# A change to a kernel

A Trainium2 kernel in Tile. Each change is traced through the code before it is run; then its result is given, and at the end why.

## The inputs

From the reference program:

~~~python
D_MODEL = 1024
BATCH = 1
SEQ = 512
DEPTH = 2
DEC_BATCH = 8
DEC_SEQ = 4
PAST_LEN = 2048
PAGE_SIZE = 128
D_S5 = D_MODEL // 2
S5_GROUP = 16
S5_GROUPS = D_S5 // S5_GROUP
S5_STATE = 64
D_NSA = D_MODEL // 2
HEAD_DIM = 64
N_HEADS = D_NSA // HEAD_DIM
N_KV = 2
GROUP_SIZE = N_HEADS // N_KV
BLOCK = 64
N_SELECT = 16
WINDOW = 512
QUERY_BLOCK = 64
ROT_DIM = HEAD_DIM // 4
ROT_HALF = ROT_DIM // 2
ROPE_THETA = 500000.0
RMS_EPS = 1e-6
NEG_INF = -1e30
FORCED_SCORE = 1e4
KV_W = N_KV * HEAD_DIM
IN_SIZES = (D_S5, D_S5, D_NSA, 6 * KV_W, 3 * N_HEADS, D_NSA, 2 * D_MODEL)
N_IN = 2 * D_S5 + 2 * D_NSA + 6 * KV_W + 3 * N_HEADS + 2 * D_MODEL
kernel_name = 'hybrid_s5_nsa_adaln_step'
~~~

The reference program's inputs, by name, type and shape:

~~~text
x_prompt: float32 [1, 512, 1024]
x_sample: float32 [8, 4, 1024]
c_prompt: float32 [1, 1024]
c_sample: float32 [8, 1024]
cache_kv: float32 [160, 2, 128, 4, 2, 64]
page_table: int32 [8, 16]
state_win: float32 [8, 2, 512, 2, 2, 64]
state_ssm: float32 [8, 2, 2, 32, 64]
ada_w: float32 [2, 1024, 3072]
ada_b: float32 [2, 3072]
norm_g: float32 [2, 1024]
w_in: float32 [2, 1024, 4888]
s5_a_re: float32 [2, 32, 64]
s5_a_im: float32 [2, 32, 64]
s5_log_dt: float32 [2, 32]
s5_b_re: float32 [2, 32, 64, 16]
s5_b_im: float32 [2, 32, 64, 16]
s5_c_re: float32 [2, 32, 16, 64]
s5_c_im: float32 [2, 32, 16, 64]
s5_d: float32 [2, 32, 16]
s5_glu_w: float32 [2, 512, 512]
s5_glu_b: float32 [2, 512]
cmp_pe: float32 [2, 2, 64, 64]
cmp_w1: float32 [2, 2, 4096, 64]
cmp_w2: float32 [2, 2, 64, 64]
w_s5_out: float32 [2, 512, 1024]
w_nsa_out: float32 [2, 512, 1024]
w_o: float32 [2, 1024, 1024]
final_g: float32 [1024]
~~~

## The kernel

This version passes the check below. Parts that the changes do not touch are left out, as marked.

~~~python
import math
from contextlib import ExitStack, nullcontext
import numpy as np
import concourse.bass as bass
import concourse.tile as tile
from concourse import mybir
from concourse.bass import ds
from concourse._compat import with_exitstack
F32 = mybir.dt.float32
F32R = mybir.dt.float32r
BF16 = mybir.dt.bfloat16
I32 = mybir.dt.int32
AF = mybir.ActivationFunctionType
ALU = mybir.AluOpType
AX = mybir.AxisListType
PSUM = bass.MemoryType.PSUM
DRAM = bass.MemoryType.DRAM
P = 128
D = 1024
T = 512
NS = 32
N = T + NS
DEPTH = 2
NB = 8
TS = 4
NPG = 16
HALVES = ((0, 256), (256, 544))
NEG = -1e30
EPS = 1e-6
MAGIC = 12582912.0
TWO_PI = 6.283185
# ... lines 32 to 35 left out
GELU_C = math.sqrt(2.0 / math.pi)
class _Mem:
    def __init__(self, nc, n):
        self.nc, self.base = nc, -(-nc.sbuf_base // 32) * 32
        nc.alloc_sbuf_tensor("arena", [P, n], F32)
        self.holes, self.n, self.placed, self.origin = [(0, n)], n, {}, {}
    def at(self, o, n, dt):
        if (o, n, dt) not in self.placed:
            self.placed[o, n, dt] = self.nc.alloc_sbuf_tensor_at(
                f"m{len(self.placed)}", [P, n], dt, offset=self.base + 4 * o, align_bytes=4).ap()
            self.origin[self.placed[o, n, dt].tensor.name] = o
        return self.placed[o, n, dt]
    def fits(self, n, keep=0):
        n = -(-n // UNIT) * UNIT
        return any(s >= n for _, s in self.holes) and sum(s for _, s in self.holes) >= n + keep
    def get(self, n, top=False):
        n = -(-n // UNIT) * UNIT
        order = sorted(self.holes, key=lambda h: (h[1], h[0]))
        for o, s in order:
            if s >= n:
                self.holes.remove((o, s))
                at = o + s - n if top else o
                if s > n:
                    self.holes.append((o, s - n) if top else (o + n, s - n))
                return _Buf(self, at, n)
        raise MemoryError(f"{n} columns, holes {sorted(self.holes)}")
    def put(self, o, n):
        hs = sorted(self.holes + [(o, n)])
        out = [hs[0]]
        for a, s in hs[1:]:
            if out[-1][0] + out[-1][1] == a:
                out[-1] = (out[-1][0], out[-1][1] + s)
            else:
                out.append((a, s))
        self.holes = out
class _Buf:
    def __init__(self, mem, o, n):
        self.mem, self.o, self.n = mem, o, n
    def v(self, *dims, dt=F32, p=P, at=0):
        n = int(np.prod(dims))
        a = self.mem.at(self.o + at, n, dt)[0:p]
        if len(dims) == 1:
            return a
        names = "abcdef"[:len(dims)]
        return a.rearrange(f"p ({' '.join(names)}) -> p {' '.join(names)}", **dict(zip(names[1:], dims[1:])))
    def free(self):
        self.mem.put(self.o, self.n)
class _Clock:
    CELL = 16
    def __init__(self, mem):
        self.mem, self.free, self.cells, self.quads = mem, {"pe": 0.0}, {}, set(range(4))
        self.covered, self.table, self.ticks, self.pass0 = {}, None, {}, 0.0
# ... lines 88 to 102 left out
    def when(self, outs, ins=()):
        rs, wr = [self.span(x) for x in ins], [self.span(x) for x in outs]
        return max([x[0, c].max() for x, c in rs] + [x[:, c].max() for x, c in wr])
    def warm(self, t0):
        return self.ticks.get(int(t0 // TICK) - 1, 0) >= WARM
    def lags(self, now):
        k = int(now // TICK)
        left = ((k + 1) * TICK - now) * (2400 if self.warm(now) else 1200)
        c = self.ticks.get(k, 0)
        return c < WARM and c + left * LAG < WARM
# ... lines 113 to 121 left out
        data = max([x[0, c].max() for x, c in rs], default=0.0)
# ... lines 123 to 174 left out
    def __init__(self, sched, name, engine):
        self.sched, self.name, self.engine = sched, name, engine
    def __getattr__(self, op):
        f = getattr(self.engine, op)
        def call(*args, **kw):
            self.sched.note(self.name, op, args, kw)
            return f(*args, **kw)
        return call
class _Sched:
    def __init__(self, mem):
        self.now, self.threads, self.events, self.mem, self.clock = 0.0, [], {}, mem, _Clock(mem)
        self.ready = 0.0
    def spawn(self, gen, prio, name=""):
        self.threads.append([prio, self.now, gen, None, name])
        return self.threads[-1]
    def note(self, e, op, args, kw):
        end = self.clock.note(e, op, args, kw)
        self.ready = max(self.ready, end)
        return end
# ... lines 194 to 232 left out
def body(ctx: ExitStack, tc: tile.TileContext, A, O):
    nc = tc.nc
    mem = _Mem(nc, ARENA)
    S = _Sched(mem)
    pe, act, dve, pool, sp = (_Engine(S, n, e) for n, e in (
        ("pe", nc.tensor), ("act", nc.scalar), ("dve", nc.vector), ("pool", nc.gpsimd), ("sp", nc.sync)))
    const = ctx.enter_context(tc.tile_pool(name="const", bufs=1))
    dram = ctx.enter_context(tc.tile_pool(name="dram", bufs=1, space=DRAM))
    pp = ctx.enter_context(tc.tile_pool(name="pp", bufs=1, space=PSUM))
    uid = [0]
    def nm(s):
        uid[0] += 1
        return f"{s}_{uid[0]}"
    B = [pp.tile([P, 512], F32, name=f"bank{i}") for i in range(8)]
    def cload(key, shape, dt=F32):
        t = const.tile(shape, dt, name="c_" + key)
        sp.dma_start(t, A[key])
        return t
    cT_raw = cload("cT", [P, 8, 9])
    C = {}
    ones = const.tile([P, P], F32, name="ones")
    dve.memset(ones, 1.0)
    epsc = const.tile([P, 1], F32, name="epsc")
    dve.memset(epsc, EPS)
    rsc = const.tile([P, 6], F32, name="rsc")
    dve.memset(rsc, 1.0)
    scT = const.tile([P, 8, 32], F32, name="scT")
    cth = const.tile([P, 8, 9], F32, name="cth")
# ... lines 261 to 264 left out
    def consts(pack):
        keys = PACKS[pack]
        n = sum(int(np.prod(shape)) for _, shape in keys)
        tl, o = const.tile([P, n], BF16 if pack == "bf" else F32, name="c_" + pack), 0
        sp.dma_start(tl, A[pack])
        for key, shape in keys:
            m = int(np.prod(shape))
            C[key] = tl[:, o:o + m]
            if len(shape) > 1:
                C[key] = C[key].rearrange("p (a b) -> p a b", b=shape[1])
            o += m
    pt = const.tile([1, P], I32, name="pt")
    def t(lat=0.0):
        return ("t", lat)
    w_ = ("w",)
    def ev(*k):
        return ("ev", k)
    def done(*k):
        S.events[k] = S.ready
    def alloc(n, top=False, keep=0):
        while not mem.fits(n, keep):
            yield "mem", n, keep
        return mem.get(n, top)
    kept = []
    def store(dst, src, buf=None, then=None):
        def go():
            yield "for", [], [src]
            yield t(ST_LAT)
            sp.dma_start(dst, src)
            if buf:
                kept.remove(buf)
            if then:
                then()
        if buf:
            kept.append(buf)
        S.spawn(go(), 3, "store")
    class Ring:
        def __init__(self, k, n, top=False):
            b = mem.get(k * n, top)
            self.b, self.i = [_Buf(mem, b.o + i * n, n) for i in range(k)], 0
        def next(self):
            self.i += 1
            assert self.b[self.i % len(self.b)] not in kept
            return self.b[self.i % len(self.b)]
        def free(self):
            for b in self.b:
                b.free()
# ... lines 312 to 315 left out
    x_dram = dram.tile([P, 8, N], F32, name="x_mid")
    L = [dict() for _ in range(DEPTH)]
# ... lines 318 to 342 left out
    def known(n):
        while len(order) < n:
            k = next(plan, None)
            if k is None:
                break
            order.append(k)
        return min(n, len(order))
    ws = dict(dma=0, hi=0, lo=0, use=0, raw=[], w=[], sub=[])
    def w_dma(upto):
        while ws["dma"] < known(upto):
            k, l, i = order[ws["dma"]]
            raw = raws.next()
            sp.dma_start(raw.v(1024), A[k][l, i])
            ws["raw"].append(raw)
            ws["dma"] += 1
    def w_hi(upto):
        while ws["hi"] < known(upto):
            raw = ws["raw"][ws["hi"]]
            hi, lo = whis.next().v(1024, dt=F32R), raw.v(1024, dt=F32R)
            act.copy(hi, raw.v(1024))
            ws["w"].append([(hi[:, j * 512:(j + 1) * 512], lo[:, j * 512:(j + 1) * 512]) for j in range(2)])
            ws["sub"].append((lo, raw.v(1024), hi))
            ws["hi"] += 1
    def w_lo(upto):
        while ws["lo"] < known(upto):
            sub(*ws["sub"][ws["lo"]])
            ws["lo"] += 1
    def wnext(key):
        i = ws["use"]
        assert order[i] == key, (order[i], key)
        w_dma(i + 2)
        w_hi(i + 1)
        w_lo(i + 1)
        ws["use"] += 1
        return ws["w"][i]
    def wahead(step):
        if step == 0:
            w_hi(ws["use"] + 1)
            w_dma(ws["use"] + 2)
        else:
            w_lo(ws["use"] + 1)
    def tr(out, src, n=P):
        pe.transpose(out, src, C["ident"][0:n, 0:n])
    dbank = [0]
    def cols(x):
        return lambda k, a, b: x[:, k, a:b]
    def mm(w, off, nk, rh, rl, h, ahead=None, o=None, ks=None):
        a, b = HALVES[h]
        ahead = h == 0 and nk == 8 if ahead is None else ahead
        if o is None:
            dbank[0] ^= 1
            o = B[dbank[0]][:, 0:b - a]
        yield "for", [o], [w[off][0][:, 0:P], w[off][1][:, 0:P]]
        for k in ks or range(nk):
            hi, lo = w[off + k // 4]
            wh = hi[:, k % 4 * P:(k % 4 + 1) * P]
            wl = lo[:, k % 4 * P:(k % 4 + 1) * P]
            pe.matmul(o, wh, rh(k, a, b), start=(k == 0), stop=False)
            pe.matmul(o, wh, rl(k, a, b), start=False, stop=False)
            pe.matmul(o, wl, rh(k, a, b), start=False, stop=(k == nk - 1))
            if k % 2 == 1:
                yield t()
            if ahead and k in (WA0, WA1):
                wahead(int(k == WA1))
        return o
    def sub(dst_lo, src, hi):
        dve.tensor_tensor(dst_lo, src, hi.bitcast(F32), op=ALU.subtract)
    def split(dst_hi, dst_lo, src):
        act.copy(dst_hi, src)
        sub(dst_lo, src, dst_hi)
    lagged = []
    def split_lag(dst_hi, dst_lo, src):
        act.copy(dst_hi, src)
        unlag()
        lagged.append((dst_lo, src, dst_hi))
    def unlag():
        while lagged:
            sub(*lagged.pop())
    def modulation(parts, na, pace, banks, between=None):
        n = 256
        for l, part in parts:
            if part == 0:
                L[l]["mod"] = const.tile([P, 24, 9], F32, name=nm("mod"))
                L[l]["amul"] = const.tile([P, 8, 9], F32, name=nm("amul"))
        todo = [(l, part, k) for l, part in parts for k in range(8)]
        aw = []
        def load(i):
            l, part, k = todo[i]
            w, rows = aw[i % na], A["ada_w"][l, k * P:(k + 1) * P, :]
            if part < 2:
                sp.dma_start(w.v(2, 512), rows.rearrange("p (s c) -> p s c", c=D)[:, 0:2, 512 * part:512 * part + 512])
            else:
                sp.dma_start(w.v(1024), rows[:, 2 * D:3 * D])
# ... lines 436 to 443 left out
        for i, (l, part, k) in enumerate(todo):
# ... lines 445 to 459 left out
            for q_ in range(2):
                tr(ps[:, q_ * P:(q_ + 1) * P], e[:, q_ * P:(q_ + 1) * P])
            src = ps[:, 0:n].rearrange("p (q j b) -> p q j b", j=4, b=32)[:, :, :, 0:9]
            cuts = [(16, 0, 4)] if part == 2 else [(8 * s_ + 4 * part, 2 * s_, 2) for s_ in range(2)]
            for i0, j0, nj in cuts:
                dst = mod[:, i0:i0 + 2 * nj, :].rearrange("p (j q) b -> p q j b", q=2)
                bia = C["ada_b"][:, l, i0:i0 + 2 * nj].rearrange("p (j q) -> p q j", q=2)
                dve.tensor_tensor(dst, src[:, :, j0:j0 + nj, :], bia[:, :, :, None].to_broadcast([P, 2, nj, 9]), op=ALU.add)
            if part < 2:
                fs = slice(4 * part, 4 * part + 4)
# ... lines 470 to 479 left out
        ps = B[2 + h]
# ... lines 481 to 498 left out
    def rstd(l, acc, r, h):
        yield from rstd_of(acc, r, h)
        done("rstd", l, h)
    def square_acc(acc, x, k, a=0, b=N, sq=None):
        if k == 0:
            act.activation(acc[:, a:b], x[:, a:b], AF.Square)
        else:
            sq = misc.next().v(N) if sq is None else sq
            act.activation(sq[:, a:b], x[:, a:b], AF.Square)
            dve.tensor_tensor(acc[:, a:b], acc[:, a:b], sq[:, a:b], op=ALU.add)
    def modulate(l):
# ... lines 510 to 529 left out
        def tokens(k, a):
            tk = evr.next().v(256)
            dve.scalar_tensor_tensor(tk, xt(k)[:, a:a + 256], amul[:, k, 0:1], rstd[:, a:a + 256],
                                     op0=ALU.mult, op1=ALU.mult)
            act.activation(hh(k, a, a + 256), tk, AF.Identity, bias=mod[:, k, 0:1])
            prev.append((hl(k, a, a + 256), tk, mod[:, k, 0:1], hh(k, a, a + 256).bitcast(F32)))
            if len(prev) > 1:
                dve.scalar_tensor_tensor(*prev.pop(0), op0=ALU.add, op1=ALU.subtract)
        def samples(ks):
            sb = [P, 4, NB, TS]
            for k2 in range(ks.start, ks.stop, 2):
                xs = xb[k2 // 2].v(2, N)[:, :, T:N]
                if l:
                    pool.tensor_tensor(ts_[:, k2:k2 + 2], xs, rstd[:, None, T:N].to_broadcast([P, 2, NS]), op=ALU.mult)
                    xs = ts_[:, k2:k2 + 2]
                xs = xs.rearrange("p k (b t) -> p k b t", t=TS)
                pool.tensor_tensor(tv[:, k2:k2 + 2], xs, amul[:, k2:k2 + 2, 1:9][:, :, :, None].to_broadcast([P, 2, NB, TS]),
                                   op=ALU.mult)
            pool.tensor_tensor(tv[:, ks], tv[:, ks], mod[:, ks, 1:9][:, :, :, None].to_broadcast(sb), op=ALU.add)
        def sample_parts(ks):
            for k2 in range(ks.start, ks.stop):
                act.copy(hh(k2, T, N), ts_[:, k2])
                pool.tensor_tensor(hl(k2, T, N), ts_[:, k2], hh(k2, T, N).bitcast(F32), op=ALU.subtract)
        for half in range(2):
            if l == 0:
                ks = range(4 * half, 4 * half + 4)
                for k in ks:
                    dve.tensor_tensor(xt(k), xt(k), rstd, op=ALU.mult)
                yield t()
                w_hi(half + 1)
                w_lo(half + 1)
                yield ev("mod", l, half)
                mod, amul = q["mod"], q["amul"]
                for k in ks:
                    x_, tk = xt(k)[:, 0:T], misc.next().v(T)
                    act.activation(hh(k, 0, T), x_, AF.Identity, scale=amul[:, k, 0:1], bias=mod[:, k, 0:1])
# ... lines 566 to 569 left out
                dve.tensor_tensor(*prev.pop(0), op=ALU.subtract)
                done("hp", l, half)
                samples(slice(ks.start, ks.stop))
                sample_parts(ks)
            else:
                for part in range(2):
                    yield ev("mod", l, part)
                yield ev("rstd", l - 1, half)
                mod, amul = q["mod"], q["amul"]
                if half:
                    samples(slice(0, 4))
                    samples(slice(4, 8))
                for k in range(8):
                    tokens(k, 256 * half)
                    if k % 2:
                        yield t()
                dve.scalar_tensor_tensor(*prev.pop(0), op0=ALU.add, op1=ALU.subtract)
                if half:
                    sample_parts(range(8))
                done("hp", l, half)
        done("h", l)
        yield t()
# ... lines 592 to 596 left out
    def dense(l):
# ... lines 598 to 601 left out
        W = lambda i: wnext(("wblk", l, i))
        pend = []
        def flush():
            while pend:
                pend.pop(0)()
        def proj(i, evac, post=None):
            w = W(i)
            for h in range(2):
                ps = yield from mm(w, 0, 8, hh, hl, h)
                flush()
                evac(ps, h)
                if post:
                    pend.append(lambda h=h: post(h))
                yield t()
        def input_u(t_):
            ub = yield from alloc(640)
            ust = ub.v(8, 80)
            pool.memset(ust[:, 0:4, 0:8], 0.0)
            pool.memset(ust[:, 4:8, 72:80], 0.0)
            def evac(ps, h):
                act.copy(ust[:, ::-1, 8 + 32 * h:40 + 32 * h], ps[:, 0:256].rearrange("p (c j) -> p j c", j=8))
                if h == 1:
                    sm = ps[:, 256:288].rearrange("p (b t) -> p t b", t=4)
                    dve.tensor_copy(ust[:, 7:3:-1, 0:8], sm)
                    dve.tensor_copy(ust[:, 3::-1, 72:80], sm)
            def keep():
                ud = q["ud", t_] = dram.tile([P, 8, 80], F32, name=nm("ud"))
                def stored():
                    ub.free()
                    done("u", l, t_)
                pend.append(lambda: store(ud, ust, None, stored))
            return evac, keep
        def job_u(t_):
            evac, keep = yield from input_u(t_)
            yield from proj(t_, evac)
            keep()
        def first_u():
# ... lines 639 to 642 left out
            if l == 0:
                outs = [[B[2 * t_ + h][:, 0:HALVES[h][1] - HALVES[h][0]] for h in range(2)] for t_ in range(2)]
                for part in range(2):
                    yield ev("hp", l, part)
                    for t_, h in ((t_, h) for t_ in range(2) for h in range(2)):
                        if t_ < EARLY:
                            yield from mm(w[t_], 0, 8, hh, hl, h, False, outs[t_][h], range(4 * part, 4 * part + 4))
                        elif part:
                            yield from mm(w[t_], 0, 8, hh, hl, h, False, outs[t_][h])
                        if part:
                            flush()
# ... lines 654 to 682 left out
        def psq():
            qbank[0] ^= 1
            return B[4 + 2 * qbank[0]]
        def job_qk(t_):
            raws_ = {}
            def evac(ps, h):
                a, b = HALVES[h]
                raw = raws_[h] = evr.next().v(288)[:, 0:b - a]
                act.activation(raw, ps, AF.Copy, scale=0.125 if t_ < 4 else 1.0)
            def post(h):
# ... lines 693 to 697 left out
                dve.tensor_tensor(t2, p2[:, 0:b - a], ropeS[:, a:b], op=ALU.mult)
                pool.tensor_tensor(raw, raw, ropeC[:, a:b], op=ALU.mult)
                pool.tensor_tensor(qk(t_, a, b), raw, t2, op=ALU.add)
                if h == 1 and t_ >= 4:
                    pool.tensor_copy(knew[:, t_ - 4], qk(t_, T))
                    store(O["kv"][l, 2] if t_ == 4 else O["win"][l, 0], qk(t_))
                if h == 1:
                    done("qk", l, t_)
            yield from proj(8 + t_, evac, post)
        def job_kv(i):
# ... lines 708 to 710 left out
            def evac(ps, h):
                a, b = HALVES[h]
                act.copy(fm[:, a:b], ps)
                if i < 16 and h == 1:
                    fxs.append(misc.next().v(T))
                    halves = [x[:, 0:T].rearrange("p (q h s) -> p q h s", q=4, h=2) for x in (fxs[0], fm)]
                    dve.tensor_copy(halves[0], halves[1][:, :, ::-1, :])
            def post_v(h):
                if h == 0:
                    return
                store(O["kv"][l, 3] if i == 16 else O["win"][l, 1], fm, fmb)
                ps = psq()
                for q_ in range(4):
                    tr(ps[:, q_ * P:(q_ + 1) * P], fm[:, q_ * P:(q_ + 1) * P])
                act.copy(vtok[:, :, i - 16, :], ps.rearrange("p (q f) -> p q f", q=4))
                ps = psq()
                tr(ps[0:32, 0:P], fm[:, T:N])
                act.copy(vtokS[:, i - 16, :], ps[0:32, 0:P])
            def post_c(h):
# ... lines 730 to 733 left out
                for q2 in range(2):
# ... lines 735 to 740 left out
                    for d2 in range(2):
                        pr = slice(d2 * 64, d2 * 64 + 64)
                        for half in range(2):
                            sw = 0 if half == d2 else 1
                            (dve.tensor_copy if half else act.copy)(
                                cpage[pr, 2 * q2:2 * q2 + 2, ty, :, 2 * half:2 * half + 2],
                                pv[pr, :, sw, :, :, d2].rearrange("p q g d -> p q d g"))
            yield from proj(i, evac, post_v if i >= 16 else post_c)
        gsbb = []
        def evac_g(ps, h):
            a, b = HALVES[h]
            if h == 0:
                gsbb.append(misc.next().v(N, p=32))
            act.activation(gsbb[0][:, a:b], ps[0:32], AF.Tanh, scale=0.5)
        def post_g(h):
            if h == 0:
                return
            ps, gsb = psq(), gsbb[0]
            for q_ in range(4):
                tr(ps[:, q_ * 32:(q_ + 1) * 32], gsb[:, q_ * P:(q_ + 1) * P], 32)
            dve.tensor_scalar(gtok[:, 0:4, :].rearrange("p q a -> p (q a)"), ps[:, 0:P], 1.0, None, op0=ALU.add)
            ps = psq()
            tr(ps[0:32, 0:32], gsb[:, T:N], 32)
            dve.tensor_scalar(gtok[0:32, 4, :], ps[0:32, 0:32], 1.0, None, op0=ALU.add)
# ... lines 765 to 774 left out
        def outputs():
            q["ogb"] = yield from alloc(4 * N)
            q["ogf"] = q["ogb"].v(4, N)
            done("ogb", l)
        S.spawn(outputs(), 2, "ogb")
        def job_zn(t_):
            yield ev("ogb", l)
            def evac_zn(ps, h):
                a, b = HALVES[h]
                o = q["ogf"][:, t_, a:b]
                act.activation(o, ps, AF.Tanh, scale=0.5)
                dve.scalar_tensor_tensor(o, o, 1.0, ps, op0=ALU.add, op1=ALU.mult)
            yield from proj(18 + t_, evac_zn)
            if t_ == 3:
                done("zn", l)
        spill = {(k, m): dram.tile([P, N], F32, name=nm(k)) for k in ("ms", "mt", "mn") for m in range(8)}
        def job_gate(k, i, m):
            buf = misc.next()
            def evac(ps, h):
                act.activation(buf.v(N)[:, slice(*HALVES[h])], ps, AF.Tanh, scale=0.5)
                if h == 1:
                    store(spill[k, m], buf.v(N), buf, lambda: done(k, l, m))
            yield from proj(i, evac)
        def job_z(t_):
            yield ev("g", l, t_)
            gf = q["g", t_].v(N)
            def evac_z(ps, h):
                a, b = HALVES[h]
                th = evr.next().v(288)[:, 0:b - a]
                act.activation(th, ps, AF.Tanh, scale=0.5)
                dve.scalar_tensor_tensor(th, th, 1.0, ps, op0=ALU.add, op1=ALU.mult)
                dve.tensor_tensor(gf[:, a:b], gf[:, a:b], th, op=ALU.mult)
            yield from proj(4 + t_, evac_z)
# ... lines 808 to 832 left out
        def load_ms(m):
            sp.dma_start(mbuf[m % 4].v(N), spill["ms", m])
            loaded.append(m)
# ... lines 836 to 878 left out
        def gates(m):
            mtb.append((yield from alloc(N)))
            if m < 3:
                mnb.append((yield from alloc(2 * N)))
            for i, k in enumerate(("mn", "mt")):
                yield ev(k, l, m)
                sp.dma_start(mnb[m % 3].v(2, N)[:, i], spill[k, m])
# ... lines 886 to 920 left out
        def final(h):
            a, b = HALVES[h]
            yield ev("rstd", l, h)
            for k in range(8):
                yk = yb.v(8, N)[:, k, a:b]
                if k in early:
                    pool.tensor_tensor(yk, yk, rr[:, a:b], op=ALU.mult)
                else:
                    dve.scalar_tensor_tensor(yk, xn(k)[:, a:b], C["final_g"][:, k:k + 1], rr[:, a:b],
                                             op0=ALU.mult, op1=ALU.mult)
                if k % 2:
                    sp.dma_start(O["y"][:, k - 1:k + 1, a:b], yb.v(8, N)[:, k - 1:k + 1, a:b])
# ... lines 933 to 983 left out
    def ps5(l):
        banks = ([7] if ("prs", l) in S.events else [2, 3]) + ([5] if ("ada", LATER) in S.events else [])
        s5bank[0] += 1
        return B[banks[s5bank[0] % len(banks)]]
    def s5_loads(l):
        kb, tb = mem.get(2068, True), mem.get(14 * 16 + 512 + 512 + 288, True)
        sp.dma_start(tb.v(16 + 512), A["s5t"][l])
        sp.dma_start(kb.v(804), A["s5k"][l])
        return kb, tb
    def s5(l, loaded):
# ... lines 994 to 996 left out
        def kv(*dims):
            r = kb.v(*dims, at=o[0])
            o[0] += int(np.prod(dims))
            return r
# ... lines 1001 to 1064 left out
        K = dict(pw=pw, mag=mag, bb=bb, cpar=cpar, dpar=dpar, f8h=f8h, f8l=f8l, h0=h0, hout=hout)
# ... lines 1066 to 1074 left out
    def s5_wa(l, K):
        pw, bb = K["pw"], K["bb"]
        for t_ in range(4):
# ... lines 1078 to 1107 left out
            fl = K["f8l"][:, i0:i0 + 4][:, :, None].to_broadcast(sh)
            pool.tensor_tensor(mx, K["mag"][:, 8, i0:i0 + 4][:, :, None, None].to_broadcast([P, 4, 2, 64]),
                               C["seg0"][:, None, None, :].to_broadcast([P, 4, 2, 64]), op=ALU.mult)
            dve.tensor_tensor(ct[:, 1], fh, cvb, op=ALU.mult)
# ... lines 1112 to 1126 left out
    def s5_wb(l, K):
        pw, bb, cpar = K["pw"], K["bb"], K["cpar"]
        for t_ in range(4):
# ... lines 1130 to 1137 left out
            tmp, bd, kp = tb.v(4, 9, 16), tb.v(4, 2, 2, 16, at=576), tb.v(15, 16, at=832)
            pool.memset(bd, 0.0)
            pool.memset(kp[:, 0:7, :], 0.0)
            for g2 in range(2):
                pr = slice(g2 * 64, g2 * 64 + 64)
                for ri in range(2):
                    pool.tensor_copy(bd[pr, :, ri, g2, :], bb[pr, ri, i0:i0 + 4, :])
            sh = [P, 4, 9, 16]
            pwb = [pw[:, ri, :, i0:i0 + 4].rearrange("p m i -> p i m")[:, :, :, None].to_broadcast(sh) for ri in range(2)]
# ... lines 1147 to 1165 left out
            kd = dram.tile([P, 15, 16], F32, name=nm("kpd"))
            sp.dma_start(kd, kp)
            yield w_
            for q_ in range(8):
                src = bass.AP(tensor=kd.tensor, offset=kd.offset + q_ * 3840, ap=[[240, 16], [16, 8], [1, P]])
                sp.dma_start(toep[:, q_, :], src)
                if q_ % 2:
                    yield w_
# ... lines 1174 to 1176 left out
    def s5_tile(l, t_, K):
# ... lines 1178 to 1215 left out
        H = db3.v(4, 2, 73, at=512)
        pool.memset(H[:, :, :, 8:9], 0.0)
        h0 = K["h0"][:, i0:i0 + 4]
        pool.tensor_copy(H[:, :, :, 0:8], h0)
        yield w_
        for ri in range(2):
# ... lines 1222 to 1233 left out
        for g2 in range(2):
            ps = ps5(l)
            pr = slice(g2 * 64, g2 * 64 + 64)
            for i in range(4):
                o = ps[:, i * 72:(i + 1) * 72]
                pe.matmul(o, Wt["toep"][:, 2 * i + g2, :], u2[:, 2 * i + g2, 0:72], start=True, stop=False)
                for ri in range(2):
                    pe.matmul(o, Wt["gm"][pr, ri, i, 1:9, :].rearrange("p m c -> p (m c)"), H[pr, i, ri, 0:72],
                              start=False, stop=(ri == 1))
            act.copy(y2v[:, g2], ps[:, 0:288].rearrange("p (i n) -> p i n", n=72))
            yield t()
        hout = K["hout"][:, i0:i0 + 4]
        pool.tensor_copy(hout[:, :, :, 0:1], H[:, :, :, 72:73])
        w1, w2 = db3.v(4, 2, 8, at=1096), db3.v(4, 2, 8, at=1160)
        p4 = [K["pw"][:, ri, 4, i0:i0 + 4][:, :, None].to_broadcast([P, 4, 8]) for ri in range(2)]
        for ri in range(2):
            pool.tensor_tensor(w1[:, :, ri, :], h0[:, :, ri, :], p4[0], op=ALU.mult)
            pool.tensor_tensor(w2[:, :, ri, :], h0[:, :, ri, :], p4[1], op=ALU.mult)
        pool.tensor_tensor(w1, w1, s[:, :, :, 72:80], op=ALU.add)
        pool.tensor_tensor(hout[:, :, 0, 1:9], w1[:, :, 0, :], w2[:, :, 1, :], op=ALU.subtract)
        pool.tensor_tensor(hout[:, :, 1, 1:9], w1[:, :, 1, :], w2[:, :, 0, :], op=ALU.add)
        yd = dram.tile([P, 8, 72], F32, name=nm("yd"))
        yield w_
# ... lines 1257 to 1276 left out
        gd = q["gd", t_] = dram.tile([P, N], F32, name=nm("gd"))
        def stored():
            gb.free()
            done("gelu", l, t_)
        store(gd, dst, None, stored)
    def gelu_back(l):
        q = L[l]
        for t_ in range(4):
            yield ev("gelu", l, t_)
            if G_EV[l]:
                yield ev(*G_EV[l])
            gb = q["g", t_] = yield from alloc(N)
            ghl = q["ghl", t_] = [(yield from alloc(N)), (yield from alloc(N))]
            sp.dma_start(gb.v(N), q["gd", t_])
            yield w_
            split(ghl[0].v(N, dt=F32R), ghl[1].v(N, dt=F32R), gb.v(N))
            done("g", l, t_)
    def page_ids(i, n=4):
        S.clock.free["sp"] = max(S.clock.free.get("sp", 0.0), S.now) + 0.3 + 0.11 * n
        _, v = nc.values_load_multi_w_load_instructions(
            pt[0:1, i:i + n], engines=[mybir.EngineType.SP], min_val=0, max_val=A["cmp"].shape[0] - 1,
            skip_runtime_bounds_check_because="the page table is clamped to the pool on chip")
        return v
    def hidden(hid, b, n, th, xb):
        v = lambda t_: t_[:, 0:2 * n].rearrange("p (n g) -> p g n", g=2)
        dve.scalar_tensor_tensor(hid[:, b, :, 0:n], v(th), 1.0, v(xb), op0=ALU.add, op1=ALU.mult)
    def keys(dst, tmp, cw2, hid, b0, n, w, bank):
        vps = bank[:, 0:w * n].rearrange("p (b n) -> p b n", b=n)
        sh = [P, n, w]
        for j in range(2):
            for g in range(2):
                pe.matmul(bank[g * 64:g * 64 + 64, 0:w * n], cw2[0:64, j, :], hid[0:64, b0:b0 + n, g, 0:w],
                          start=True, stop=True)
            dve.tensor_tensor(dst if j == 0 else tmp, vps,
                              C["kcC" if j == 0 else "kcS"][:, None, 0:w].to_broadcast(sh), op=ALU.mult)
            yield w_
        dve.tensor_tensor(dst, dst, tmp, op=ALU.add)
        dve.tensor_scalar(dst, dst, 0.5, None, op0=ALU.mult)
    def products(ck, cw1, npx, bank):
        for d in range(32):
            for ty in range(2):
                pe.matmul(bank[ty * 64:ty * 64 + 64, 0:npx * 4], cw1[ty][:, d, :], ck[:, 0:npx, ty, d, :],
                          start=(d == 0), stop=(d == 31))
            if d % PROD_STEP == PROD_STEP - 1:
                yield t(PROD_GAP)
    def compressed_of(l):
        q = L[l]
        if "kcb" not in q:
            q["kcb"] = None
            kcb = q["kcb"] = yield from alloc(8 * 32 + 2 * P + 16 + 512 + 1 + 128)
            q["kcT"], q["vc"], q["cw2"] = kcb.v(8, 32), kcb.v(2, P, at=256), kcb.v(2, 64, at=1041)
            sp.dma_start(q["cw2"], A["cw2"][l])
            done("kcb", l)
        yield ev("kcb", l)
# ... lines 1331 to 1389 left out
    def compress_new(l):
# ... lines 1391 to 1399 left out
        hb = yield from alloc(64 + 32 * 2 + 16 + 64 + 64 + 1, True)
        pbias = hb.v(1, at=272)
        hid, xb, th = hb.v(1, 2, 32), hb.v(32, at=64), hb.v(32, at=96)
        kc, kt1, hrep, vcr = hb.v(1, 8, at=128), hb.v(1, 8, at=136), hb.v(4, 2, 8, at=144), hb.v(64, p=64, at=208)
        for ty in range(2):
            sp.dma_start(cw1[ty], A["cw1"][l, :, ty])
        yield w_
        sp.dma_start(q["cpage"][:, 4].rearrange("p t d c -> p (t d c)"), A["pe4"][l])
        yield w_
        yield from products(q["cpage"], cw1, 5, B[4])
        dve.tensor_copy(pbias, B[4][:, 16:17])
        dve.tensor_scalar(xb[:, 0:16], B[4][:, 0:16], pbias, None, op0=ALU.add)
        act.activation(th[:, 0:16], xb[:, 0:16], AF.Tanh, scale=0.5)
        hidden(hid, 0, 8, th, xb)
        yield w_
        yield from keys(kc, kt1, cw2, hid, 0, 1, 8, B[4])
        pool.memset(kcbd, 0.0)
        for g in range(2):
            dve.tensor_copy(kcbd[g * 64:g * 64 + 64, g, :], kc[g * 64:g * 64 + 64, 0, :])
        dve.tensor_copy(hrep, hid[:, 0:1, :, 0:8].to_broadcast([P, 4, 2, 8]))
        yield w_
        pe.matmul(B[4][0:64, 0:64], hrep[64:128].rearrange("p r g n -> p (r g n)"), cw2[64:128, 0, :],
                  start=True, stop=True)
        act.activation(vcr, B[4][0:64, 0:64], AF.Copy, scale=0.5)
        dve.tensor_tensor(vcbd, vcr[:, None, :].to_broadcast([64, 8, 64]),
                          C["bd8"][0:64, :, None].to_broadcast([64, 8, 64]), op=ALU.mult)
        for b in cwb + [hb, q["cpb"]]:
            b.free()
        done("kcbd", l)
    def prompt(l):
        q = L[l]
        for e in ("qkv", "kcbd"):
            yield ev(e, l)
        qk, vtok, gtok, kcbd, vcbd = (q[k] for k in ("qk", "vtok", "gtok", "kcbd", "vcbd"))
        pb = []
        for _ in range(4):
            pb.append((yield from alloc(T, True)))
        prob, probT = pb[0:2], pb[2:4]
        sb = yield from alloc(64 + 8 + 2 * P + 8 * 4, True)
        sc, mx8, scTs = sb.v(8, 8), sb.v(8, at=64), [sb.v(P, p=64, at=72 + P * i) for i in range(2)]
        units = [(qt, at, r) for qt in range(4) for r in range(4) for at in range(2)]
        kb = []
        for _ in range(4):
            kb.append((yield from alloc(T, True)))
        ks = [[kb[2 * at + g].v(T, dt=F32R) for g in range(2)] for at in range(2)]
        qb = yield from alloc(2 * 384, True)
        qhs = [qb.v(2, P, dt=F32R, at=384 * i) for i in range(2)]
        qls = [qb.v(P, dt=F32R, at=384 * i + 256) for i in range(2)]
        half = [slice(0, 64), slice(64, 128)]
        for at in range(2):
            for g in range(2):
                src = qk(4 + at)[half[g], 0:T]
                act.copy(ks[at][g][half[g]], src)
                sub(ks[at][g][half[1 - g]], src, ks[at][g][half[g]])
            q["qkb"][4 + at].free()
        def queries(qt, r):
            qh, ql = qhs[r % 2], qls[r % 2]
            for g in range(2):
                src, hi = qk(r)[half[g], qt * P:(qt + 1) * P], qh[half[g], g]
                act.copy(hi, src)
                pool.tensor_copy(qh[half[1 - g], g], hi.bitcast(F32))
                sub(ql[half[g]], src, hi)
        sums = [sb.v(2, at=328 + 2 * i) for i in range(2)]
        rs = [sb.v(2, at=332 + 2 * i) for i in range(2)]
        nmx = [sb.v(1, at=336 + i) for i in range(4)]
        po = B[6]
        gvs = [gtok[:, qt, 0:24].rearrange("p (a g r) -> p a r g", a=3, g=2) for qt in range(4)]
        cm = [C["cmask"], C["cvalid"]]
        sh8 = [P, 8, 8]
        i2 = [0]
        def tbank(g):
            if g and ("gelu", l, 3) in S.events and ("ada", LATER) in S.events:
                return B[5]
            return B[7 if g and ("smp", l) in S.events else 4]
        def compressed(qt, step):
            ps = B[4][:, 0:64]
            if step == 0:
                for r in range(4):
                    pe.matmul(ps[:, r * 16:(r + 1) * 16], qk(r)[:, qt * P:(qt + 1) * P],
                              kcbd.rearrange("p g n -> p (g n)"), start=True, stop=True)
                dve.tensor_tensor(sc, ps.rearrange("p (h n) -> p h n", n=8),
                                  cm[0][:, qt, None, :].to_broadcast(sh8), op=ALU.add)
                dve.tensor_reduce(mx8, sc, axis=AX.X, op=ALU.max)
                dve.tensor_tensor(sc, sc, mx8[:, :, None].to_broadcast(sh8), op=ALU.subtract)
                act.activation(sc, sc, AF.Exp)
            elif step == 1:
                dve.tensor_reduce(mx8, sc, axis=AX.X, op=ALU.add)
                dve.reciprocal(mx8, mx8)
                m8v = mx8.rearrange("p (r g) -> p r g", g=2)
                dve.tensor_tensor(m8v, m8v, gvs[qt][:, 0], op=ALU.mult)
                dve.tensor_tensor(sc, sc, cm[1][:, qt, None, :].to_broadcast(sh8), op=ALU.mult)
                dve.tensor_tensor(sc, sc, mx8[:, :, None].to_broadcast(sh8), op=ALU.mult)
            else:
                ps = tbank(1)[0:64, 0:P]
                tr(ps, sc.rearrange("p h n -> p (h n)"))
                act.copy(scTs[qt % 2], ps)
        def scores(u):
            qt, at, r = u
            nk = (qt + 1) * P
            for g in range(2):
                ps = B[2 + g]
                pe.matmul(ps[:, 0:nk], qhs[r % 2][:, g], ks[at][g][:, 0:nk], start=True, stop=False)
                pe.matmul(ps[:, 0:nk], qls[r % 2][half[g]], ks[at][g][half[g], 0:nk], start=False, stop=True)
                pe.matmul(ps[:, nk - P:nk], C["identb"], C["trib"], start=False, stop=True, skip_group_check=True)
        def maxima(u):
            nk = (u[0] + 1) * P
            i2[0] ^= 1
            for g in range(2):
                dve.tensor_reduce(nmx[2 * i2[0] + g], B[2 + g][:, 0:nk], axis=AX.X, op=ALU.max, negate=True)
        def exponents(u):
            nk = (u[0] + 1) * P
            for g in range(2):
                act.activation(prob[g].v(T)[:, 0:nk], B[2 + g][:, 0:nk], AF.Exp, bias=nmx[2 * i2[0] + g],
                               accum_out=sums[i2[0]][:, g:g + 1])
        def normalise(u):
            qt, at, r = u
            nk = (qt + 1) * P
            rc = rs[i2[0]]
            dve.reciprocal(rc, sums[i2[0]])
            for g in range(2):
                p_ = prob[g].v(T)[:, 0:nk]
                dve.tensor_scalar(p_, p_, rc[:, g:g + 1], gvs[qt][:, 1 + at, r, g:g + 1], op0=ALU.mult, op1=ALU.mult)
        def transposes(u, g):
            qt = u[0]
            nk = (qt + 1) * P
            ps = tbank(g)
            ps = ps[:, 256:256 + nk] if g and ps is B[4] and qt < 2 else ps[:, 0:nk]
            for kt in range(qt + 1):
                tr(ps[:, kt * P:(kt + 1) * P], prob[g].v(T)[:, kt * P:(kt + 1) * P])
            return probT[g].v(T)[:, 0:nk], ps
        def pv(u):
            qt, at, r = u
            for kt in range(qt + 1):
                for g in range(2):
                    pe.matmul(po[g * 64:g * 64 + 64, r * P:(r + 1) * P], vtok[:, kt, at, g * 64:g * 64 + 64],
                              probT[g].v(T)[:, kt * P:(kt + 1) * P], start=(at == 0 and r == 0 and kt == 0),
                              stop=False, skip_group_check=True)
        def finish(qt):
            for r in range(4):
                pe.matmul(po[:, r * P:(r + 1) * P], vcbd[:, 2 * r:2 * r + 2, :].rearrange("p h d -> p (h d)"),
                          scTs[qt % 2], start=False, stop=True, skip_group_check=True)
            qs = slice(qt * P, (qt + 1) * P)
            ogf = q["ogf"]
            dve.tensor_tensor(ogf[:, :, qs], po.rearrange("p (r q) -> p r q", r=4), ogf[:, :, qs], op=ALU.mult)
        yield ev("cmp", l)
        done("prs", l)
        queries(0, 0)
        queries(0, 1)
        for step in range(3):
# ... lines 1549 to 1553 left out
        for i, u in enumerate(units):
            qt, at, r = u
            nk, last = (qt + 1) * P, i + 1 == len(units)
            yield "for", [B[2], B[3]]
            normalise(u)
            if not last:
                scores(units[i + 1])
                maxima(units[i + 1])
            yield "for", [], [p_.v(T)[:, 0:nk] for p_ in prob]
            one = qt > 1 and tbank(1) is B[4]
            first = transposes(u, 0)
# ... lines 1565 to 1572 left out
            if at == 1 and 4 * qt + r < 14:
                queries(qt + (r + 2) // 4, (r + 2) % 4)
            yield "for", [], [p_.v(T)[:, 0:nk] for p_ in probT] + [sc]
            pv(u)
            if i < 24 and i % 8 in (3, 4, 5):
# ... lines 1578 to 1581 left out
        yield w_
        for b in pb + kb + [sb, qb]:
            b.free()
        ogf, ogh = q["ogf"], []
# ... lines 1586 to 1591 left out
        for r in range(4):
            sub(ogl[:, r, 0:T], ogf[:, r, 0:T], ogh[r].v(N, dt=F32R)[:, 0:T])
        done("prompt", l)
    def sample(l):
# ... lines 1596 to 1624 left out
        def tv(*dims, p=None):
            r = qbb.v(*dims, p=p, at=o[0])
            o[0] += int(np.prod(dims))
            return r
        qb = tv(NB, 2, TS, 4)
        nsel, gs, fk = tv(32), tv(3), tv(6, 2)
        nm_, sm, rc = tv(6), tv(6), tv(1)
# ... lines 1632 to 1635 left out
        pieces = sb.v(6, 2, 64, at=1056 + P)
        pool.memset(qb, 0.0)
        for g in range(2):
            pr = slice(g * 64, g * 64 + 64)
            for r in range(4):
                pool.tensor_copy(qb[pr, :, g, :, r], qk(r)[pr, T:N].rearrange("p (b t) -> p b t", t=TS))
        qcol = lambda b: qb[:, b].rearrange("p g t r -> p (g t r)")
        ps = B[7]
        def select(gr):
# ... lines 1645 to 1674 left out
        def unit(i):
# ... lines 1676 to 1716 left out
            if new:
                for b4 in range(4):
                    pe.matmul(ps[32 * b4:32 * b4 + 32, 0:P], pN[:, 32 * b4:32 * b4 + 32], vtokS[:, at, :],
                              start=False, stop=True)
            act.copy(pieces[:, c].rearrange("p g d -> p (g d)"), ps[:, 0:P])
            yield w_
        def combine(gr):
# ... lines 1724 to 1741 left out
            for g in range(2):
                pr = slice(g * 64, g * 64 + 64)
                cs = slice(T + 16 * gr, T + 16 * gr + 16)
                o_ = ogf[pr, :, cs].rearrange("p r (b t) -> p r b t", t=TS)
                src = ps[0:64, 0:P].rearrange("p (b g t r) -> p g r b t", b=4, g=2, t=TS)[:, g]
                for r in range(4):
                    dve.tensor_tensor(o_[:, r], src[:, r], o_[:, r], op=ALU.mult)
            yield w_
        for i, (gr, c) in enumerate(units):
# ... lines 1751 to 1763 left out
        for r in range(4):
            sub(ogl[:, r, T:N], ogf[:, r, T:N], ogh[r])
        for b in q["qkb"][0:4] + [q["vtb"], q["kcb"]]:
            b.free()
# ... lines 1768 to 1770 left out
    def main():
# ... lines 1772 to 1783 left out
        C["gluh"] = const.tile([P, DEPTH, 4], F32, name="gluh")
        yield ev("h", 0)
        pool.tensor_scalar(C["gluh"], C["glu_b"].rearrange("p (l m) -> p l m", m=4), 0.5, None, op0=ALU.mult)
        def first_cmp():
            yield ev(*CMP_EV)
            yield from compress(0)
        S.spawn(first_cmp(), CMP_PRIO, "cmp")
        S.spawn(s5(0, s5_loads(0)), S5_PRIO, "s5")
        def later():
            yield ev(*ADA_EV)
            yield from modulation(LATER, ADA_N, ADA_PACE, [B[5]])
# ... lines 1795 to 1806 left out
    L = {i: dict() for i in range(DEPTH)}
# ... lines 1808 to 1811 left out
MANUAL = True
ST_LAT = 0.3
CMP_KEEP = 7000
UNIT = 272
ARENA = 49504
LATER = ((0, 2),) + tuple((l, part) for l in range(1, DEPTH) for part in range(3))
ADA_N = 1
ADA_PACE = 2
ADA_PRIO = 25
ADA_EV = 'h', 0
CMP_LATE = 5
S5W_LAT = 1.5
CMP_LAT = 0.5
PG_LAT = 1.9
CKB = (1, 2)
S5_D = (1, 1)
WA_PRIO = 2
WB_PRIO = 6
S5_PRIO = 6
CMP_PRIO = 15
G_EV = (('cmp', 0), None)
CMP_EV = 'h', 0
PREFIX = ((0, 1, 2, 3, 12, 13, 16, 17, 14, 15, 8, 9, 10, 11, 38), (0, 1, 12, 17, 13, 16, 14, 15, 8, 2, 9, 3, 10, 11, 38))
FAIR = 12
EARLY = 1
TICK, WARM = 10240 / 3000, 3060
LAG = 0
PROD_STEP = 2
PROD_GAP = 0
CK_LATE = 0
SM_PRIO = 5
PR_PRIO = 20
KV_KEEP = 2176
# ... lines 1845 to 1848 left out
PACKS = {
    "k0": [("ident", [P]), ("ada_b", [DEPTH, 24]), ("norm_g", [DEPTH, 8]), ("mvals", [9]), ("cvals", [64]), ("seg0", [64]),
           ("dmask", [16])],
    "k1": [("swap", [P]), ("ropeC", [N]), ("ropeS", [N]), ("glu_b", [DEPTH * 4]), ("kcC", [32]), ("kcS", [32]),
           ("cmask", [4, 8]), ("cvalid", [4, 8]), ("newmask", [2, 32]), ("winmask", [4]), ("selrow", [2, P]), ("gmask", [8]),
           ("kvmask", [2]), ("bmask", [4]), ("sum4", [P]), ("bd8", [8]), ("final_g", [8])],
    "bf": [("identb", [P]), ("trib", [P])],
}
def _consts():
# ... lines 1858 to 1867 left out
    def tables(pos):
        ang = (pos.astype(f)[:, None] * inv[None, :]).astype(f).astype(np.float64)
        C = np.ones((64, len(pos)))
        S = np.zeros((64, len(pos)))
        C[0:8] = C[8:16] = np.cos(ang).T
        S[0:8] = -np.sin(ang).T
        S[8:16] = np.sin(ang).T
        return np.concatenate([C, C]).astype(f), np.concatenate([S, S]).astype(f)
    pos = np.concatenate([np.arange(T), np.tile(2048 + np.arange(TS), NB)])
    c["ropeC"], c["ropeS"] = tables(pos)
    c["kcC"], c["kcS"] = tables(np.arange(32) * 64 + 63)
    import ml_dtypes
    c["identb"] = np.eye(P).astype(ml_dtypes.bfloat16)
    i = np.arange(P)
    c["trib"] = np.where(i[None, :] <= i[:, None], 0.0, NEG).astype(ml_dtypes.bfloat16)
    q = np.arange(T).reshape(4, P).T
    ok = (np.arange(8) * 64 + 63)[None, None, :] <= q[:, :, None]
# ... lines 1885 to 1904 left out
    c["mvals"] = np.tile(np.arange(9, dtype=f), (P, 1))
    c["cvals"] = np.tile(np.arange(1, 65, dtype=f), (P, 1))
# ... lines 1907 to 1910 left out
def _layout(I):
# ... lines 1912 to 1923 left out
    cols = [np.arange(512), z0 + sf, q0 + hp, kvx(2), kvx(4), kvx(0), kvx(1), kvx(3), kvx(5),
            zn0 + hp, m0 + np.arange(2048), g0 + np.tile(np.arange(24), 6)[:P]]
    cols = np.concatenate(cols)
    w = I["w_in"][:, :, cols]
    d["wblk"] = ca(w.reshape(DEPTH, 8, P, 39, P).transpose(0, 3, 2, 1, 4).reshape(DEPTH, 39, P, 1024))
    def half(w):
        n = w.shape[2] // 256
        return ca(w.reshape(DEPTH, 4, P, n, 2, P).transpose(0, 3, 2, 4, 1, 5).reshape(DEPTH, n, P, 1024))
    d["glu_b"] = ca(I["s5_glu_b"][:, sf].reshape(DEPTH, 4, P).transpose(2, 0, 1))
    d["gluw"] = half(I["s5_glu_w"][:, sf][:, :, sf])
    d["s5ow"] = half(I["w_s5_out"][:, sf])
    d["nsaow"] = half(I["w_nsa_out"][:, hp])
    d["wo"] = ca(I["w_o"].reshape(DEPTH, 8, P, 8, P).transpose(0, 3, 2, 1, 4).reshape(DEPTH, 8, P, 1024))
    gp = lambda a: a.reshape(DEPTH, 16, 2, 64).transpose(0, 2, 3, 1).reshape(DEPTH, P, 16)
# ... lines 1938 to 1968 left out
_OUTS = {"y": (P, 8, N), "kv": (DEPTH, 4, P, N), "win": (DEPTH, 2, P, N), "winpk": (DEPTH, NB, P, 508),
# ... lines 1970 to 1985 left out
def build(arrays):
    import concourse.bacc as _bacc
    import concourse.tile as _tile
    nc = _bacc.Bacc("TRN2", target_bir_lowering=False, num_devices=1)
    A = {n: nc.dram_tensor("in_" + n, a.shape, mybir.dt.from_np(a.dtype), kind="ExternalInput").ap()
         for n, a in arrays.items()}
    O = {n: nc.dram_tensor("out_" + n, s, F32, kind="ExternalOutput").ap() for n, s in _OUTS.items()}
    with _tile.TileContext(nc) as tc:
        body(tc, A, O)
    return nc
def kernel(**inputs):
    from concourse.bass_utils import run_bass_kernel_spmd as _run
    arrays = _layout({k: np.asarray(v) for k, v in inputs.items()})
    nc = build(arrays)
    r = _run(nc, [{"in_" + n: a for n, a in arrays.items()}], core_ids=[0])
    return _unlayout({n: r.results[0]["out_" + n] for n in _OUTS})
~~~

## The check

Each version is built for the chip and then run in the instruction-level simulator with its race detector on. The run must end, and the outputs must be finite and agree with the reference within bounds. A version can fail by a data race, a semaphore race, a deadlock, NaN or inf, wrong values, a read of memory that it has not written, or a refusal by the build. The simulator fills memory that was never written with NaN and refuses most reads of bytes that still belong to an earlier tile. Tile gives a tile its slot at its first write; tiles of one tag take their slots in the order in which the code first writes them, while other ready work may be reordered; a deadlock over slots is found when the kernel is built.

## Change 1, to the kernel above

~~~diff
--- before.py
+++ after.py
@@ -1442,10 +1442,13 @@
         for _ in range(4):
             kb.append((yield from alloc(T, True)))
         ks = [[kb[2 * at + g].v(T, dt=F32R) for g in range(2)] for at in range(2)]
-        qb = yield from alloc(2 * 384, True)
-        qhs = [qb.v(2, P, dt=F32R, at=384 * i) for i in range(2)]
-        qls = [qb.v(P, dt=F32R, at=384 * i + 256) for i in range(2)]
+        qb = yield from alloc(2 * 512, True)
+        qhs = [qb.v(2, P, dt=F32R, at=512 * i) for i in range(2)]
+        qls = [qb.v(2, P, dt=F32R, at=512 * i + 256) for i in range(2)]
         half = [slice(0, 64), slice(64, 128)]
+        for i in range(2):
+            for g in range(2):
+                pool.memset(qls[i][half[1 - g], g].bitcast(F32), 0.0)
         for at in range(2):
             for g in range(2):
                 src = qk(4 + at)[half[g], 0:T]
@@ -1458,7 +1461,7 @@
                 src, hi = qk(r)[half[g], qt * P:(qt + 1) * P], qh[half[g], g]
                 act.copy(hi, src)
                 pool.tensor_copy(qh[half[1 - g], g], hi.bitcast(F32))
-                sub(ql[half[g]], src, hi)
+                sub(ql[half[g], g], src, hi)
         sums = [sb.v(2, at=328 + 2 * i) for i in range(2)]
         rs = [sb.v(2, at=332 + 2 * i) for i in range(2)]
         nmx = [sb.v(1, at=336 + i) for i in range(4)]
@@ -1499,8 +1502,9 @@
             for g in range(2):
                 ps = B[2 + g]
                 pe.matmul(ps[:, 0:nk], qhs[r % 2][:, g], ks[at][g][:, 0:nk], start=True, stop=False)
-                pe.matmul(ps[:, 0:nk], qls[r % 2][half[g]], ks[at][g][half[g], 0:nk], start=False, stop=True)
-                pe.matmul(ps[:, nk - P:nk], C["identb"], C["trib"], start=False, stop=True, skip_group_check=True)
+                pe.matmul(ps[:, 0:nk], qls[r % 2][:, g], ks[at][g][:, 0:nk], start=False, stop=True)
+            for g in range(2):
+                pe.matmul(B[2 + g][:, nk - P:nk], C["identb"], C["trib"], start=False, stop=True, skip_group_check=True)
         def maxima(u):
             nk = (u[0] + 1) * P
             i2[0] ^= 1
~~~

### Trace

1. The hunks, in order.
- Hunk 1a: `qb` in the SBUF arena grows from `2 * 384` to `2 * 512` columns. `qhs[i]` keeps shape [P, 2, P] at `512 * i`. `qls[i]` goes from [P, P] to [P, 2, P] at `512 * i + 256`, dtype F32R.
- Hunk 1b: four new `pool.memset` on `qls[i][half[1 - g], g].bitcast(F32)`.
- Hunk 2: `sub` in `queries` writes `ql[half[g], g]` in place of `ql[half[g]]`.
- Hunk 3: the second score matmul reads all 128 partitions of `qls[r % 2][:, g]` and `ks[at][g][:, 0:nk]`. The mask matmuls into `B[2]` and `B[3]` move to a loop of their own after both groups.

2. Layout and arena space. `get` rounds to `UNIT = 272`. Before: 768 / 272 = 2.82, so 3 units, 816 columns. After: 1024 / 272 = 3.76, so 4 units, 1088 columns. The views are `qhs[0]` at 0..255, `qls[0]` at 256..511, `qhs[1]` at 512..767 and `qls[1]` at 768..1023. They are disjoint and end below 1088. `ARENA` is unchanged, so the SBUF total is the same. Can the extra unit block for ever? `alloc` loops on `while not mem.fits(n, keep): yield "mem", n, keep`, so the thread waits for a hole of 4 units. At that point `prompt` holds 8 buffers of 2 units plus `sb` of 2 units, out of 49504 / 272 = 182. What the other threads hold is in lines left out, so the total cannot be formed. The growth is one unit, and `qb` is freed in `for b in pb + kb + [sb, qb]`.

3. Who writes `qls` before the first read? For slot i, the memsets give: g = 0 zeroes partitions 64..127 of block 0; g = 1 zeroes partitions 0..63 of block 1. `queries` gives: g = 0 writes partitions 0..63 of block 0; g = 1 writes partitions 64..127 of block 1. Together the four quarters cover [128, 2, 128]. `queries(0, 0)` fills slot 0 and `queries(0, 1)` fills slot 1, both written before the loop over `units`. All writes and the matmul read go through the one AP held in `qls[i]`; `bitcast` alters the dtype of the view only. No later line writes the zeroed quarters, so they stay zero for all 32 units.

4. Does the memset race with the earlier owner of those columns? The arena views come from `alloc_sbuf_tensor_at`, one name per offset, size and dtype, at offsets that earlier buffers used. The first writers of `qb` were `act.copy`, `pool.tensor_copy` and the DVE `sub`; the memsets now come first on the `qls` columns. They are traced after `alloc` returns, hence after the earlier owner's `free()`, which follows its last traced access. They are ordinary traced instructions under Tile, which tracks the write after read and the later read after write. The same mechanism orders every reused buffer here, for example `pool.memset(ust[:, 0:4, 0:8], 0.0)` straight after `alloc(640)`. A different hole may be picked, and later placements shift, but each follows a `free()` in trace order.

5. Legality of the memset. It runs on GpSimd and targets SBUF, so the ban on PSUM does not apply. Start partitions are 0 and 64 with 64 partitions, 128 contiguous four-byte elements, aligned at `base + 4 * o`. The view written is F32, and the consumer reads F32R. Is an F32-typed producer of an F32R matmul operand refused? The Trainium skill does not say, apart from DMA casts. The nearest printed case is `pool.tensor_copy(qh[half[1 - g], g], hi.bitcast(F32))`, whose output is typed F32R, so it differs. `w_hi` has `raw` written as F32 by DMA and then rewritten through the F32R view by `sub`. The value 0.0 is the same bits in either type. This point stays open as a risk that the printed lines neither confirm nor exclude.

6. Neighbours on Pool. The memsets have no inputs and write four disjoint regions. The next Pool instruction of this thread is the `tensor_copy` in `queries`, reading `hi` in `qhs`, written by ScalarE, not by a memset. The warning that consecutive Pool instructions are no barrier between cores concerns a read of the previous Pool output, and no such read arises.

7. Values. `ks[at][g]` holds the high part of the key on `half[g]` (`act.copy`) and the low part on `half[1 - g]` (`sub`). The first matmul contracts `qh[:, g]`, with q_hi on both halves: q_hi·k_hi + q_hi·k_lo. The second formerly gave q_lo·k_hi over 64 partitions. Now, for g = 0: partitions 0..63 give q_lo·k_hi, partitions 64..127 give 0·k_lo. For g = 1 the halves swap: 64..127 give q_lo·k_hi, 0..63 give 0·k_lo. The low part is a finite difference written over all T columns, so the product is zero and not NaN. The sum is unchanged.

8. Slots over the trips. Units 0 and 1 (qt 0, r 0) read slot 0. At i = 0 the loop issues `scores(units[1])`; at i = 1 it issues `scores(units[2])` on slot 1, then `queries(0, 2)` rewrites slot 0, after both of its readers. At i = 13 (qt 1, r 2) `queries(2, 0)` writes slot 0, read by unit 16 at i = 15. The last refill is at qt 3, r 1 (13 < 14): `queries(3, 3)` into slot 1 for units 30 and 31. The wider read of block g overlaps the `sub` write on `half[g]`, so Tile holds each refill behind its readers.

9. Matmul shapes. Stationary [128, 128] F32R, moving [128, nk] F32R, nk = 128, 256, 384, 512, output within one bank. Both operands start at partition 0, the same form as the first matmul.

10. PSUM bits under the new order. The sequence is: start on `B[2]`, add on `B[2]`, start on `B[3]`, add on `B[3]`, mask on `B[2]`, mask on `B[3]`. Does the start on `B[3]` clear the bits of `B[2]`? The Trainium skill's page "PSUM — Partial Sum Buffer" states that the first-matmul flag clears only the bank holding the output, and that the last flag has no effect on the bits. `B[2]` and `B[3]` are separate [P, 512] tiles, each a full bank. The mask matmul therefore adds onto columns nk − 128..nk − 1: 0..127 for unit 0, 384..511 for unit 31. It keeps `skip_group_check=True`. Matmuls start and complete in program order, and all in `scores` are now full-row, which removes its 64-row tiles from these banks. No yield lies inside `scores`, so no other thread's matmul is traced between them. `maxima` reads both banks after the masks, ordered by Tile.

11. Weighing. No fault follows from the printed lines: coverage, values, slots and PSUM bits all close. Two possible risks remain: a refusal of the F32-typed memset feeding an F32R operand, and a stall or shifted schedule from the extra arena unit. The riskiest new access is the 128-partition read of `qls[r % 2][:, g]`, closed by `pool.memset(qls[i][half[1 - g], g].bitcast(F32), 0.0)` together with `sub(ql[half[g], g], src, hi)`. The version is expected to pass.

Verdict before the run: it passes the check (chance of passing: 77 in 100).

### Result

The version passed the check. It also gave the right result on a Trainium2 chip.

## Why change 1 passed

A near version read memory that it had not written, or went out of bounds:

~~~text
RuntimeError: Attempt to read data for sbuf tensor m178_3615 (id: 200) accessed memory that's potentially conflicting with
  - m180_3617 (line 44, id: 202)
~~~

From that version to this one:

~~~diff
--- before.py
+++ after.py
@@ -1449,5 +1449,5 @@
         for i in range(2):
             for g in range(2):
-                pool.memset(qb.v(2, P, at=512 * i + 256)[half[1 - g], g], 0.0)
+                pool.memset(qls[i][half[1 - g], g].bitcast(F32), 0.0)
         for at in range(2):
             for g in range(2):
~~~

The weakest place is the widened read in `scores`: `pe.matmul(ps[:, 0:nk], qls[r % 2][:, g], ks[at][g][:, 0:nk], ...)` takes all 128 partitions, while `sub(ql[half[g], g], src, hi)` writes only 64. The other 64 come from `pool.memset(qls[i][half[1 - g], g].bitcast(F32), 0.0)`, so they add 0·k_lo and the sum is unchanged.

The name under which the zeros are written decides the case. In the code, `_Mem.at` keeps one tensor per key `(o, n, dt)`. `qls[i]` is the tensor with n = 256 and dt = F32R, and `bitcast` stays on it. The near version wrote `qb.v(2, P, at=512 * i + 256)`, with the default `dt=F32`: same offset, same size, another key, hence a second tensor over the same bytes. The zeroed quarters then belonged to that tensor, and the simulator refuses most reads of bytes that belong to another tile, here the score matmul's read of `qls[r % 2][:, g]`. The message shows this form: a read of `m178_3615` conflicting with `m180_3617`. It does not give their roles. The names count up by creation, and four views `qhs[0]`, `qhs[1]`, `qls[0]`, `qls[1]` precede the first F32 view, so `qls[0]` lies two before it; 178 and 180 are likely that pair. The near version on a chip: not run.

The trace in hindsight. Step 3 decided it: the four quarters are covered, and through the one AP in `qls[i]`. Step 8 holds on recount: at i = 13 (qt 1, r 2) the call `queries(qt + (r + 2) // 4, (r + 2) % 4)` is `queries(2, 0)`, which writes slot 0. The build accepted the F32-typed memset, which settles step 5; the build also finished, which settles the stall of step 2, a step resting on left-out lines. Step 4 assumed Tile orders accesses across arena names, unprinted behaviour.

To carry over. When a change widens a read onto padding in an arena whose views are separate tensors keyed by offset, size and dtype, check that the fill is written through the same tensor that the reader uses, with `bitcast` for another dtype.
